# A change to a kernel

A Trainium2 kernel in raw Bass. Each change is traced through the code before it is run; then its result is given, and at the end why.

## The inputs

From the reference program:

~~~python
D_MODEL = 1024
BATCH = 1
SEQ = 128
DEPTH = 4
DEC_BATCH = 1
DEC_SEQ = 512
PAST_LEN = 256
GRID_W = 64
N_MIXERS = 3
N_POOL = (DEPTH + 2) // 3
N_HGRN = (DEPTH + 1) // 3
N_DIFF = DEPTH // 3
POOL_WINDOWS = (2, 4, 8, 16)
POOL_GROUP = D_MODEL // len(POOL_WINDOWS)
HGRN_EXPAND = 128
HGRN_HEADS = D_MODEL // HGRN_EXPAND
HGRN_DK = HGRN_EXPAND
HGRN_DV = D_MODEL // HGRN_HEADS
CHUNK = 32
DIFF_HEAD_DIM = 64
DIFF_HEADS = D_MODEL // (2 * DIFF_HEAD_DIM)
Q_BLOCK = 128
ROPE_BASE = 10000.0
D_FF = ((8 * D_MODEL // 3) + 127) // 128 * 128
CONV_W = 3
EPS = 1e-6
kernel_name = 'hybrid_diffusion_pool_hgrn2_diffattn_step'
F32 = jnp.float32
_drawn_inputs = setup_inputs
def setup_inputs(seed: int = 0) -> dict:
    key = jax.random.key(seed)
    ks = jax.random.split(key, 32)
    nrm = jax.random.normal
    d = D_MODEL
    return {
        'x_prompt': nrm(ks[0], (BATCH, SEQ, d), F32),
        'x_sample': nrm(ks[1], (DEC_BATCH, DEC_SEQ, d), F32),
        'state_hgrn': nrm(ks[2], (DEC_BATCH, N_HGRN, 2, HGRN_HEADS, HGRN_DK, HGRN_DV), F32),
        'cache_k': nrm(ks[3], (DEC_BATCH, N_DIFF, PAST_LEN, DIFF_HEADS, 2, DIFF_HEAD_DIM), F32),
        'cache_v': nrm(ks[4], (DEC_BATCH, N_DIFF, PAST_LEN, DIFF_HEADS, 2 * DIFF_HEAD_DIM), F32),
        'c': nrm(ks[5], (DEC_BATCH, d), F32),
        'c_ctx': nrm(ks[6], (d,), F32),
        'ada_w': nrm(ks[7], (DEPTH, d, 6 * d), F32) * (0.5 * d ** -0.5),
        'ada_b': nrm(ks[8], (DEPTH, 6 * d), F32) * 0.01,
        'norm1': 1.0 + 0.02 * nrm(ks[9], (DEPTH, d), F32),
        'norm2': 1.0 + 0.02 * nrm(ks[10], (DEPTH, d), F32),
        'final_norm': 1.0 + 0.02 * nrm(ks[11], (d,), F32),
        'pool_w': nrm(ks[12], (N_POOL, len(POOL_WINDOWS), POOL_GROUP, POOL_GROUP), F32) * POOL_GROUP ** -0.5,
        'pool_scale': 1.0 + 0.02 * nrm(ks[13], (N_POOL, d), F32),
        'hgrn_w_in': nrm(ks[14], (N_HGRN, d, 5 * d), F32) * d ** -0.5,
        'hgrn_lb': nrm(ks[15], (2, DEPTH, d), F32) * 0.5,
        'hgrn_norm': 1.0 + 0.02 * nrm(ks[16], (N_HGRN, HGRN_DV), F32),
        'hgrn_w_out': nrm(ks[17], (N_HGRN, d, d), F32) * d ** -0.5,
        'diff_w_in': nrm(ks[18], (N_DIFF, d, 3 * d), F32) * d ** -0.5,
        'diff_lambda': nrm(ks[19], (N_DIFF, 4, DIFF_HEAD_DIM), F32) * 0.1,
        'diff_subln': 1.0 + 0.02 * nrm(ks[20], (N_DIFF, 2 * DIFF_HEAD_DIM), F32),
        'diff_w_out': nrm(ks[21], (N_DIFF, d, d), F32) * d ** -0.5,
        'ffn_w_up': nrm(ks[22], (DEPTH, d, 2 * D_FF), F32) * d ** -0.5,
        'ffn_conv_w': nrm(ks[23], (DEPTH, CONV_W, CONV_W, 2 * D_FF), F32) * (1.0 / CONV_W),
        'ffn_conv_b': nrm(ks[24], (DEPTH, 2 * D_FF), F32) * 0.01,
        'ffn_w_down': nrm(ks[25], (DEPTH, D_FF, d), F32) * D_FF ** -0.5,
    }
def setup_inputs(seed=0):
    import zlib
    import numpy as np
    out = dict(_drawn_inputs(seed))
    spreads = {}
    factors = {'state_hgrn': 3.899,
     'norm2': 5.27,
     'final_norm': 7.848,
     'pool_scale': 6.048,
     'hgrn_norm': 33.468,
     'diff_lambda': 4.461,
     'diff_subln': 63.87,
     'ffn_conv_b': 8.0}
    for name, (base, spread) in spreads.items():
        noise = np.random.default_rng([zlib.crc32(name.encode()), seed]).standard_normal(out[name].shape)
        drawn = base * np.exp(spread * noise) if base else spread * noise
        out[name] = __import__('jax').numpy.asarray(drawn.astype(out[name].dtype))
    for name, factor in factors.items():
        out[name] = (out[name] * factor).astype(out[name].dtype)
    return out
~~~

## The kernel

This version passes the check below. Parts that the changes do not touch are left out, as marked.

~~~python
from contextlib import ExitStack
import math
import concourse.bass as bass
from concourse import mybir
F32 = mybir.dt.float32
F32R = mybir.dt.float32r
U32 = mybir.dt.uint32
ACT = mybir.ActivationFunctionType
ALU = mybir.AluOpType
AX = mybir.AxisListType
P = 128
D_MODEL = 1024
KT = D_MODEL // P
N_SAMPLE, N_PROMPT = 512, 128
T = N_SAMPLE + N_PROMPT
GRID_W = 64
ROWS = N_SAMPLE // GRID_W
DEPTH = 4
D_FF = ((8 * D_MODEL // 3) + 127) // 128 * 128
NPAIR = D_FF // P
HEADS = 8
LEVELS = 7
PAST = 256
EPS = 1e-6
KINDS = [i % 3 for i in range(DEPTH)]
CHUNKS_MOD = 48
RING_G = 10
SEGMENTS = [("up", 0, 10), ("down", 0, 8), ("up", 10, 8), ("down", 8, 4), ("up", 18, 2), ("up", 20, 2),
            ("down", 12, 6), ("down", 18, 4)]
RANGES = [(0, N_SAMPLE, 0), (N_SAMPLE, T, 1)]
BANK = 512
OUT = BANK - T // 2
HALVES = [(0, T // 2), (T // 2, T)]
SLOTS = 4
SCALE = 64 ** -0.5
MOD_AT = OUT + T
POOL_WINDOWS = (2, 4, 8, 16)
def tile_plan():
    plan = [("mod", 0, c, KT) for c in range(CHUNKS_MOD)]
    for layer, kind in enumerate(KINDS):
        mods = [("mod", layer + 1, c, KT) for c in range(CHUNKS_MOD)] if layer + 1 < DEPTH else []
        if kind == 1:
            for h in range(HEADS):
                plan += [("hgrn_in", layer, part * HEADS + h, KT) for part in (0, 3, 4, 1, 2)]
            plan += [("hgrn_out", layer, o, KT) for o in range(KT)]
        elif kind == 2:
            for h in range(HEADS):
                plan += [("diff_in", layer, part * HEADS + h, KT) for part in (0, 1, 2)]
            plan += [("diff_out", layer, o, KT) for o in range(KT)]
        for what, p0, n in SEGMENTS:
            if what == "up":
                for p in range(p0, p0 + n):
                    for index in (p, NPAIR + p):
                        plan += mods[:1] + [("up", layer, index, KT)]
                        mods = mods[1:]
            else:
                for o in range(KT):
                    if p0 + n == NPAIR and mods:
                        plan += mods[:1]
                        mods = mods[1:]
                    plan.append(("down", layer, (p0, n, o), n))
        assert not mods
    return plan
PLAN = tile_plan()
NTILES = len(PLAN)
NJOBS = sum(what != "mod" for what, *_ in PLAN)
def trunk(nc, dram):
    ctx = ExitStack()
    with ctx:
        def sb(name, shape, dt=F32):
            return ctx.enter_context(nc.sbuf_tensor(name, shape, dt))
        def sem(name):
            return ctx.enter_context(nc.semaphore(name))
# ... lines 74 to 79 left out
        w_lo = [sb(f"w_lo{j}", [P, KT * P], F32R) for j in range(SLOTS)]
        g_base = nc.sbuf_base
        g_hi = sb("g_hi", [P, RING_G, T], F32R)
        g_lo = sb("g_lo", [P, RING_G, T], F32R)
        sil_cond = sb("sil_cond", [P, KT * 2])
        cond = sb("cond", [P, KT, 4], F32R)
        mod = sb("mod", [P, 2, CHUNKS_MOD * 2])
        mod_b = sb("mod_b", [P, DEPTH, CHUNKS_MOD * 2])
        norms = sb("norms", [P, 2 * DEPTH + 1, KT * 2])
        mod_a = sb("mod_a", [P, KT * 2])
        norms_h = sb("norms_h", [P, 2])
        small = sb("small", [P, 32])
        ones_d = sb("ones_d", [P, P])
        ones_h = sb("ones_h", [P, P])
        ident = sb("ident", [P, P])
        unit = T * 4
        arena_base = nc.sbuf_base
        arena_size = 45 * 1024
        sb("arena", [P, arena_size // 4])
        U = T
        class Region:
            def __init__(self, name, spare=True):
                self.name, self.at, self.n = name, arena_base, 0
                self.spare = [g_base + 8 * unit, g_base + 9 * unit, g_base + 18 * unit, g_base + 19 * unit] if spare else []
            def __call__(self, what, elems, dt=F32):
                if self.spare and elems == U:
                    return nc.alloc_sbuf_tensor_at(f"{self.name}_{what}", [P, elems], dt, offset=self.spare.pop())
                a = nc.alloc_sbuf_tensor_at(f"{self.name}_{what}", [P, elems], dt, offset=self.at)
                self.at += elems * 4
                assert self.at <= arena_base + arena_size, (self.name, what, self.at - arena_base - arena_size)
                return a
        ffn = Region("ffn", spare=False)
        rstd = ffn("rstd", U)
        sq = [ffn("sq0", U), ffn("sq1", U)]
        hf = [ffn("hf0", U), ffn("hf1", U)]
        kept = ffn.at
        conv = ffn("conv", 2 * NPAIR * 10)
        acc_a, acc_v, sil = [[ffn(f"{what}{u}", U) for u in range(2)] for what in ("acc_a", "acc_v", "sil")]
        pool = Region("pool")
# ... lines 119 to 145 left out
        NK = N_SAMPLE + PAST
# ... lines 147 to 150 left out
        acc = [ctx.enter_context(nc.psum_tensor(f"acc{j}", [P, 1024], F32)) for j in range(SLOTS)]
# ... lines 152 to 155 left out
        hi_done, lo_done, job_done, job_used = sem("hi_done"), sem("lo_done"), sem("job_done"), sem("job_used")
# ... lines 157 to 162 left out
        mod_ready, mod_a_ready = sem("mod_ready"), sem("mod_a_ready")
# ... lines 164 to 180 left out
        y_ready, y_stored = sem("y_ready"), sem("y_stored")
        first, first_t, n = {}, {}, 0
        for t, (what, layer, index, nk) in enumerate(PLAN):
            if what != "mod":
                first.setdefault((what, layer), n)
                first_t.setdefault((what, layer), t)
                n += 1
        for layer in range(DEPTH):
            first_t["up", layer] -= layer + 1 < DEPTH
        POOL_LAYERS = [layer for layer in range(DEPTH) if KINDS[layer] == 0]
        pools = {layer: i for i, layer in enumerate(POOL_LAYERS)}
        mixer_loads, at = {}, 0
        for layer in range(DEPTH):
            at += 16 * (3, 2, 4)[KINDS[layer]]
            mixer_loads[layer] = at
        plain_norms = {2 * layer for layer in POOL_LAYERS}
        split_norms = [sum(1 for m in range(k) if m not in plain_norms) for k in range(2 * DEPTH + 2)]
        N_CONST = 6
        def x_updates(k):
            if k % 2 and KINDS[k // 2] == 0:
                return x_ready, KT * pools[k // 2]
            if k % 2:
                return job_used, first[("hgrn_out" if KINDS[k // 2] == 1 else "diff_out", k // 2)]
            layer = k // 2
            return job_used, first[("up", layer - 1)] + 2 * NPAIR + KT * (sum(what == "down" for what, *_ in SEGMENTS) - 1)
        wall, out_y = dram["wall"], dram["y"]
        def layer_parts():
            return [(layer, KINDS[layer]) for layer in range(DEPTH)]
        def segments(layer):
            n, t, k = first["up", layer], first_t["up", layer], (layer + 1) * CHUNKS_MOD
            for what, p0, count in SEGMENTS:
                mods = layer + 1 < DEPTH and (what == "up" or p0 + count == NPAIR)
                yield what, p0, count, n, t, mods, k
                jobs = 2 * count if what == "up" else KT
                n, t = n + jobs, t + jobs
                if mods:
                    t, k = t + (jobs if what == "up" else 4), k + jobs
        def loop(eng, iters, body):
            if iters == 1:
                body(0)
            else:
                with eng.Fori(0, iters) as i:
                    body(i)
        block = ctx.enter_context(nc.Block())
        @block.sync
        def _(sp):
# ... lines 227 to 229 left out
            sp.dma_start(mod_b[:], dram["ada_b"]).then_inc(bias_landed, 16)
            for dst, src in ((x[:], dram["x"]), (norms[:], dram["norms"]), (ones_d[:], dram["ones_d"]),
                             (ones_h[:], dram["ones_h"]), (ident[:], dram["ident"]), (norms_h[:], dram["norms_h"])):
                sp.dma_start(dst, src).then_inc(loaded, 16)
# ... lines 234 to 242 left out
        def _(pl):
            with pl.Fori(0, NTILES // SLOTS) as i:
                for j in range(SLOTS):
                    pl.wait_ge(hi_done, i * SLOTS + (j + 1))
                    nc.gpsimd.tensor_tensor(w_lo[j][:], w_raw[j][:], w_hi[j][:].bitcast(F32),
                                            ALU.subtract).then_inc(lo_done, 1)
        @block.tensor
        def _(pe):
            def product(out, terms, skip=False):
                for k, (a, b) in enumerate(terms):
                    mm = nc.tensor.matmul(out, a, b, start=(k == 0), stop=(k == len(terms) - 1), skip_group_check=skip)
                return mm
            def job(n, t, ps, j, nk, hi, lo, h_at=None):
                pe.wait_ge(lo_done, t + 1)
                if not (isinstance(n, int) and n < SLOTS):
                    pe.wait_ge(job_used, n - (SLOTS - 1))
                for c0, c1 in HALVES:
                    for k in range(nk):
# ... lines 261 to 265 left out
                        for u, (w, h) in enumerate(terms):
                            mm = nc.tensor.matmul(result[ps][:, c0:c1], w, h, start=(k == 0 and u == 0),
                                                  stop=(k == nk - 1 and u == 2))
                mm.then_inc(job_done, 1)
            def job_steps(n0, t0, a, b, depth, h_at=None):
                for step in range(a, b):
# ... lines 272 to 283 left out
                    if k == KT - 1:
                        mm.then_inc(job_done, 1)
            def mod_tile(t, j, ps, at=MOD_AT):
                pe.wait_ge(lo_done, t + 1)
                mm = product(acc[ps][:, at:at + 4], [(w[j][:, kt * P:(kt + 1) * P], cond[:, kt, :])
                                                             for kt in range(KT) for w in (w_hi, w_lo)])
                mm.then_inc(job_done, 1)
            def mod_tiles(i):
                for c in range(SLOTS):
                    if not (isinstance(i, int) and i == 0):
                        pe.wait_ge(mod_ready, i * SLOTS + (c - SLOTS + 1))
                    mod_tile(i * SLOTS + c, c, c)
            def norm(k, n_used):
                if n_used:
                    pe.wait_ge(job_used, n_used)
                for kt in range(KT):
                    pe.wait_ge(sq_done, KT * k + kt + 1)
                    for c0, c1 in HALVES:
                        mm = nc.tensor.matmul(result[0][:, c0:c1], ones_d[:], sq[kt % 2][:, c0:c1],
                                              start=(kt == 0), stop=(kt == KT - 1))
                    mm.then_inc(sq_used, 1)
            def head_norm(h0, ps):
                pe.wait_ge(osq_done, h0 + 1)
                for c0, c1, _ in RANGES:
                    mm = nc.tensor.matmul(ps[:, c0:c1], ones_h[:], sq[0][:, c0:c1], start=True, stop=True)
                mm.then_inc(oms_done, 1)
            def tokens(dst, src, tiles):
                for c in range(tiles):
                    mm = nc.tensor.transpose(dst[:, c * P:(c + 1) * P], src[:, c * P:(c + 1) * P], ident[:])
                return mm
            pe.wait_ge(silu_cond_done, 2)
            mod_tiles(0)
            with pe.Fori(1, CHUNKS_MOD // 8) as i:
                mod_tiles(i)
            pe.wait_ge(mod_ready, CHUNKS_MOD // 2)
            pe.wait_ge(loaded, 16 * N_CONST)
            hd = 0
            for layer, kind in layer_parts():
                n_used = first.get(("up", layer), 0) if kind == 0 else first[("hgrn_in" if kind == 1 else "diff_in", layer)]
                norm(2 * layer, n_used)
                if kind == 0:
                    pe.wait_ge(mixer_landed, mixer_loads[layer])
                    pe.wait_ge(sqrt_done, 2 * layer + 1)
                    for g in range(4):
                        if layer == 0 and g < 3:
                            for group in range(CHUNKS_MOD // 8 + 2 * g, CHUNKS_MOD // 8 + 2 * g + 2):
                                pe.wait_ge(mod_ready, SLOTS * group)
                                for c in range(SLOTS):
                                    mod_tile(SLOTS * group + c, c, 0, MOD_AT + 4 * c)
                        pe.wait_ge(pool_ready, KT * pools[layer] + 2 * g + 2)
                        for o in range(2):
                            u = 2 * g + o
                            j = 1 + u % 3
                            if u >= 3:
                                pe.wait_ge(x_ready, KT * pools[layer] + u - 2)
                            for c0, c1 in HALVES:
                                mm = product(result[j][:, c0:c1],
                                             [(pool_w[:, ((g * 2 + i) * 2 + o) * P:((g * 2 + i) * 2 + o + 1) * P],
                                               pool_d[:, 2 * g + i, c0:c1]) for i in range(2)])
                            mm.then_inc(pool_done, 1)
                elif kind == 1:
                    pe.wait_ge(mixer_landed, mixer_loads[layer])
                    n0, t0 = first[("hgrn_in", layer)], first_t[("hgrn_in", layer)]
                    job_steps(n0, t0, 0, 5 * KT, 2, KT * split_norms[2 * layer])
                    for h in range(HEADS):
                        def next_steps(point):
                            if h + 1 < HEADS:
                                job_steps(n0 + 5 * (h + 1), t0 + 5 * (h + 1), 4 * point, 4 * point + 4, 2)
# ... lines 352 to 355 left out
                        for level in range(LEVELS + 1):
# ... lines 357 to 365 left out
                            for c in range(5):
# ... lines 367 to 371 left out
                                def halves(t, half):
                                    return t[:, at].rearrange("p (b h m) -> p b h m", h=2, m=m)[:, :, half, :]
                                nc.tensor.matmul(halves(acc[s], 1), kf[:, at], halves(qf, 1), start=True, stop=True)
                                mm = nc.tensor.matmul(halves(acc[s], 0), kb[:, at], halves(qb, 0), start=True, stop=True)
# ... lines 376 to 409 left out
                    def scores_of(tile, kcache):
                        at = slice(tile * P, (tile + 1) * P)
                        for c in range(2):
                            rows = slice(64 * c, 64 * c + 64)
                            if tile < 4:
                                nc.tensor.matmul(acc[1 + c][:, 0:512], qr[rows, at], kr[rows, 0:512], start=True, stop=True)
                                mm = nc.tensor.matmul(acc[1 + c][:, 512:768], qr[rows, at], kcache[rows, :], start=True, stop=True)
                            else:
                                mm = nc.tensor.matmul(acc[1 + c][:, 0:P], qr[rows, at], kr[rows, at], start=True, stop=True)
                        mm.then_inc(sc_done, 1)
# ... lines 420 to 469 left out
                for what, p0, count, n, t, mods, k in segments(layer):
                    def body(i, what=what, p0=p0, count=count, n=n, t=t, mods=mods, begins=False):
                        per = 1 + mods
                        for j in range(SLOTS):
# ... lines 474 to 486 left out
                    if what == "up" and p0 == 0:
                        body(0, begins=True)
                        with pe.Fori(1, count // 2) as i:
                            body(i)
                    elif what == "up":
                        loop(pe, count // 2, body)
                    else:
                        pe.wait_ge(g_ready, g_at + p0 + count)
                        if mods:
                            body(0)
                            body(0, n=n + SLOTS, t=t + 2 * SLOTS, mods=False)
                        else:
                            loop(pe, 2, body)
            norm(2 * DEPTH, NJOBS)
        @block.scalar
        def _(act):
            steps = [0]
            def link(ins):
                ins.then_inc(act_step, 1)
                steps[0] += 1
                act.wait_ge(act_step, steps[0])
            def high(t, j):
                act.wait_ge(raw_landed[j], (t - j) * 4 + 16)
                if not (isinstance(t, int) and t < SLOTS):
                    act.wait_ge(job_done, t - (SLOTS - 1))
                nc.scalar.activation(w_hi[j][:], w_raw[j][:], ACT.Copy).then_inc(hi_done, 1)
            def ahead(t, j):
                if isinstance(t, int) and t + 3 >= NTILES:
                    return
                high(t + 3, (j + 3) % SLOTS)
            def ahead4(i, t):
                for j in range(SLOTS):
                    ahead(i * SLOTS + (t + j), j)
            def mixer_constants(layer):
                what = {0: ((inv, dram["inv"]), (pool_w, dram["pool_w"][pools.get(layer, 0)]),
                            (sg, dram["pool_scale"][pools.get(layer, 0)])),
                        1: ((masks, dram["masks"]), (lb_in, dram["lb"])),
                        2: ((cos, dram["cos"]), (sin, dram["sin"]), (turn, dram["turn"]), (lam_in, dram["lam"]))}[KINDS[layer]]
                for dst, src in what:
                    act.dma_start(dst[:], src).then_inc(mixer_landed, 16)
            def norm(k, plain):
                for kt in range(KT):
                    if k:
                        updated, before = x_updates(k)
                        act.wait_ge(updated, before + kt + 1)
                        if kt == 0:
                            act.wait_ge(h_full, KT * k)
                            if split_norms[k]:
                                act.wait_ge(h_ready, KT * split_norms[k])
                    if KT * k + kt >= 2:
                        act.wait_ge(sq_used, KT * k + kt - 1)
                    nc.scalar.activation(sq[kt % 2][:], x[:, kt, :], ACT.Square).then_inc(sq_done, 1)
                act.wait_ge(sq_used, KT * (k + 1))
                if k % 2 == 0 and k < 2 * DEPTH:
                    mixer_constants(k // 2)
                nc.scalar.activation(rstd[:], result[0], ACT.Sqrt, bias=EPS).then_inc(sqrt_done, 1)
                if k == 2 * DEPTH:
                    return
                layer, c0_b = k // 2, 24 * (k % 2)
                for kt in range(KT):
                    act.wait_ge(scaled, KT * k + kt + 1)
                    dst = pool_h[:, kt, :] if plain else h_hi[:, kt, :]
                    for c0, c1, row in RANGES:
                        b = 2 * (c0_b + kt) + row
                        ins = nc.scalar.activation(dst[:, c0:c1], sq[kt % 2][:, c0:c1], ACT.Identity,
                                                   bias=mod[:, layer % 2, b:b + 1])
                    ins.then_inc(h_full, 1)
            def head_norm(h0, src, ps, last, moved=False):
                act.wait_ge(*last)
                if h0:
                    act.wait_ge(o_ready, h0)
                nc.scalar.activation(sq[0][:], src[:, 0:T], ACT.Square).then_inc(osq_done, 1)
                if moved:
                    nc.scalar.activation(sq[1][:], src[:, 0:T], ACT.Copy).then_inc(o_moved, 1)
                act.wait_ge(oms_done, h0 + 1)
                nc.scalar.activation(rstd[:], ps[:, 0:T], ACT.Sqrt, bias=EPS).then_inc(osqrt_done, 1)
            def high_o(h0, h):
                act.wait_ge(o_full, h0 + 1)
                nc.scalar.activation(g_hi[:, h, :], sq[1][:], ACT.Copy).then_inc(o_rounded, 1)
            act.wait_ge(cond_landed, 16)
            nc.scalar.activation(sq[0][:, 0:2 * KT], sil_cond[:], ACT.Sigmoid).then_inc(act_step, 1)
            for j in range(3):
                high(j, j)
            act.wait_ge(silu_cond_done, 1)
            nc.scalar.activation(cond[:, :, 0:2], sil_cond[:].rearrange("p (k r) -> p k r", r=2), ACT.Copy).then_inc(act_step, 1)
            ahead4(0, 0)
            with act.Fori(1, CHUNKS_MOD // 8) as i:
                ahead4(i, 0)
            act.wait_ge(loaded, 16 * N_CONST)
            hd = 0
            for layer, kind in layer_parts():
                norm(2 * layer, kind == 0)
                if layer == 0:
                    with act.Fori(0, CHUNKS_MOD // 8) as i:
                        ahead4(i, CHUNKS_MOD // 2)
                if kind == 1:
                    n0, t0 = first[("hgrn_in", layer)], first_t[("hgrn_in", layer)]
                    act.wait_ge(lb_sem, 1)
                    nc.scalar.activation(lb_in[:], lb_in[:], ACT.Exp).then_inc(lb_sem, 1)
                    def project_head(h):
                        for part in range(5):
                            n, t = n0 + 5 * h + part, t0 + 5 * h + part
                            ahead(t, t % SLOTS)
                            if part in (1, 2, 4):
                                act.wait_ge(job_done, t + 1)
                                dst = {1: f_f, 2: f_b, 4: gates[h % 2]}[part]
                                if part == 1 and h:
                                    act.wait_ge(level_ready, (h - 1) * (LEVELS + 2) + 3)
                                nc.scalar.activation(dst[:], result[n % 2], ACT.Sigmoid).then_inc(sig_done, 1)
                    project_head(0)
                    for h in range(HEADS):
# ... lines 598 to 605 left out
                        hd += 1
                    t0 = first_t[("hgrn_out", layer)]
                    for o in range(KT):
                        ahead(t0 + o, (t0 + o) % SLOTS)
                elif kind == 2:
                    act.wait_ge(lam_sem, 1)
                    nc.scalar.activation(small[:, 2:4], small[:, 0:2], ACT.Exp).then_inc(lam_sem, 1)
                    n0, t0 = first[("diff_in", layer)], first_t[("diff_in", layer)]
                    qt = 0
                    for h in range(2):
# ... lines 616 to 619 left out
                    for h in range(HEADS):
# ... lines 621 to 624 left out
                        def exps(tile):
                            nk = NK if tile < 4 else P
                            act.wait_ge(mx_ready, 5 * h + tile + 1)
                            for c in range(2):
                                nc.scalar.activation(prob[c][:, 0:nk], acc[1 + c][:, 0:nk], ACT.Exp,
                                                     bias=small[:, 10 + c:11 + c], scale=SCALE,
                                                     accum_out=small[:, 12 + c:13 + c]).then_inc(exp_done, 1)
                        if h:
                            high_o(hd, h - 1)
# ... lines 634 to 658 left out
                for what, p0, count, n, t, mods, k in segments(layer):
                    per = 1 + mods
                    if what == "up":
                        def finish(d, side, slot):
                            if not (isinstance(d, int) and d < 2):
                                act.wait_ge(g_ready, d - 1)
                            nc.scalar.activation(sil[side][:], acc_a[side][:], ACT.Silu).then_inc(silu_done, 1)
                            act.wait_ge(gated, d + 1)
                            nc.scalar.activation(g_hi[:, slot, :], sil[side][:], ACT.Copy).then_inc(g_rounded, 1)
                        def body(i, fresh, n=n, t=t, p0=p0, per=per):
                            for pair in range(2):
                                p = i * 2 + (p0 + pair)
                                done = i * 2 + (g_at + p0 + pair)
                                for side in range(2):
                                    j = 2 * pair + side
                                    for u in range(per * j, per * j + per):
                                        tile = i * (SLOTS * per) + (t + u)
                                        ahead(tile, u % SLOTS)
                                    act.wait_ge(job_done, tile + 1)
                                    if not (isinstance(done, int) and done < 2):
                                        act.wait_ge(gated, done - 1)
# ... lines 680 to 692 left out
                        if layer == 0 and p0 == 0:
                            body(1, False)
                            start = 2
                        if count // 2 > start:
                            with act.Fori(start, count // 2) as i:
                                body(i, False)
                        if p0 != 18:
                            act.wait_ge(job_used, n + 2 * count - 1)
                            finish(g_at + p0 + count - 1, 1, (p0 + count - 1) % RING_G)
                    elif t + KT + 3 > NTILES:
                        for u in range(KT):
                            ahead(t + u, u % SLOTS)
                    else:
                        with act.Fori(0, 3 if mods else 2) as i:
                            ahead4(i, t)
            norm(2 * DEPTH, True)
            act.wait_ge(st_stored, 16 * HEADS)
            act.wait_ge(kv_stored, 32 * HEADS)
        @block.vector
        def _(dve):
            V = nc.vector
            steps = [0]
            def link(ins):
                ins.then_inc(dve_step, 1)
                steps[0] = steps[0] + 1
                dve.wait_ge(dve_step, steps[0])
            def linked_loop(iters, per, body, start=0):
                base = steps[0]
                if iters - start == 1:
                    body(start)
                    assert steps[0] == base + per
                    return
                with dve.Fori(start, iters) as i:
                    steps[0] = i * per + (base - start * per)
                    body(i)
                steps[0] = base + per * (iters - start)
            def mod_tile(k, ps, layer, at=MOD_AT):
                c = (k - layer * CHUNKS_MOD) * 2
                out = mod[:, layer % 2, bass.ds(c, 2)]
                link(V.tensor_tensor(out, acc[ps][:, at:at + 2], mod_b[:, layer, bass.ds(c, 2)], ALU.add))
                V.tensor_tensor(out, acc[ps][:, at + 2:at + 4], out, ALU.add).then_inc(mod_ready, 1)
            def norm(k, plain):
                layer = k // 2
                if k < 2 * DEPTH:
                    dve.wait_ge(mod_ready, (layer + 1) * CHUNKS_MOD if k else CHUNKS_MOD // 2)
                    s0 = 2 * (24 * (k % 2) + 8)
                    V.scalar_tensor_tensor(out=mod_a[:], in0=mod[:, layer % 2, s0:s0 + 2 * KT], scalar=1.0,
                                           in1=norms[:, k, :], op0=ALU.add, op1=ALU.mult).then_inc(mod_a_ready, 1)
                    dve.wait_ge(mod_a_ready, k + 1)
                dve.wait_ge(sqrt_done, k + 1)
                V.reciprocal(rstd[:], rstd[:]).then_inc(rstd_done, 1)
                dve.wait_ge(rstd_done, k + 1)
                for kt in range(KT):
                    if k == 2 * DEPTH:
                        V.scalar_tensor_tensor(out=pool_h[:, kt, :], in0=x[:, kt, :], scalar=norms[:, k, 2 * kt:2 * kt + 1],
                                               in1=rstd[:], op0=ALU.mult, op1=ALU.mult).then_inc(y_ready, 1)
                        continue
                    if kt >= 2 and plain:
                        dve.wait_ge(h_full, KT * k + kt - 1)
                    elif kt >= 2:
                        dve.wait_ge(h_ready, KT * split_norms[k] + kt - 1)
                    for c0, c1, row in RANGES:
                        ins = V.scalar_tensor_tensor(out=sq[kt % 2][:, c0:c1], in0=x[:, kt, c0:c1],
                                                     scalar=mod_a[:, 2 * kt + row:2 * kt + row + 1],
                                                     in1=rstd[:, c0:c1], op0=ALU.mult, op1=ALU.mult)
                    ins.then_inc(scaled, 1)
                    if not plain and kt >= 1:
                        low_h(k, kt - 1)
                if k < 2 * DEPTH and not plain:
                    low_h(k, KT - 1)
            def low_h(k, kt):
                dve.wait_ge(h_full, KT * k + kt + 1)
                layer, c0_b = k // 2, 24 * (k % 2)
                for c0, c1, row in RANGES:
                    b = 2 * (c0_b + kt) + row
                    ins = V.scalar_tensor_tensor(out=h_lo[:, kt, c0:c1], in0=sq[kt % 2][:, c0:c1],
                                                 scalar=mod[:, layer % 2, b:b + 1], in1=h_hi[:, kt, c0:c1].bitcast(F32),
                                                 op0=ALU.add, op1=ALU.subtract)
                ins.then_inc(h_ready, 1)
            def add_x(o, src, scalars, at):
                for c0, c1, row in RANGES:
                    ins = V.scalar_tensor_tensor(out=x[:, o, c0:c1], in0=src[:, c0:c1],
                                                 scalar=scalars[:, bass.ds(at + row, 1)],
                                                 in1=x[:, o, c0:c1], op0=ALU.mult, op1=ALU.add)
                return ins
            def project(n, t, layer):
                for o in range(KT):
                    dve.wait_ge(job_done, t + o + 1)
                    add_x(o, result[(n + o) % SLOTS], mod[:, layer % 2, :], 2 * (16 + o)).then_inc(job_used, 1)
            def head_norm(h0, src, gain, gated_by):
                dve.wait_ge(osqrt_done, h0 + 1)
                link(V.reciprocal(rstd[:], rstd[:]))
                link(V.tensor_tensor(sq[1][:], src[:, 0:T], rstd[:], ALU.mult))
                if gated_by is not None:
                    V.scalar_tensor_tensor(out=sq[1][:], in0=sq[1][:], scalar=gain, in1=gated_by[:],
                                           op0=ALU.mult, op1=ALU.mult).then_inc(o_full, 1)
                else:
                    V.tensor_scalar(sq[1][:], sq[1][:], gain, None, ALU.mult).then_inc(o_full, 1)
            def low_o(h0, h):
                dve.wait_ge(o_rounded, h0 + 1)
                V.tensor_tensor(g_lo[:, h, :], sq[1][:], g_hi[:, h, :].bitcast(F32), ALU.subtract).then_inc(o_ready, 1)
# ... lines 794 to 801 left out
                for l in range(DEPTH):
                    ins = V.tensor_tensor(by_layer[l], by_layer[l], top, ALU.subtract)
                ins.then_inc(lb_sem, 1)
                dve.wait_ge(lb_sem, 2)
                link(V.tensor_tensor(rest, by_layer[0], by_layer[1], ALU.add))
                for l in range(2, DEPTH):
                    link(V.tensor_tensor(rest, rest, by_layer[l], ALU.add))
                link(V.reciprocal(rest, rest))
                for l in range(2, layer + 1):
                    link(V.tensor_tensor(by_layer[1], by_layer[1], by_layer[l], ALU.add))
                link(V.tensor_tensor(top, by_layer[1], rest, ALU.mult))
                link(V.tensor_scalar(lb[:, 2 * KT:4 * KT], lb[:, 0:2 * KT], -1.0, 1.0, ALU.mult, ALU.add))
            link(V.memset(small[:], 0.0))
            dve.wait_ge(act_step, 1)
            V.tensor_tensor(sil_cond[:], sil_cond[:], sq[0][:, 0:2 * KT], ALU.mult).then_inc(silu_cond_done, 1)
            dve.wait_ge(act_step, 2)
            V.tensor_tensor(cond[:, :, 2:4], sil_cond[:].rearrange("p (k r) -> p k r", r=2), cond[:, :, 0:2].bitcast(F32),
                            ALU.subtract).then_inc(silu_cond_done, 1)
            def mod_tiles(i):
                for c in range(SLOTS):
                    dve.wait_ge(job_done, i * SLOTS + (c + 1))
                    mod_tile(i * SLOTS + c, c, 0)
            dve.wait_ge(bias_landed, 16)
            linked_loop(CHUNKS_MOD // 8, 4, mod_tiles)
            dve.wait_ge(loaded, 16 * N_CONST)
            hd = 0
            for layer, kind in layer_parts():
                norm(2 * layer, kind == 0)
                if kind == 0:
                    dve.wait_ge(mixer_landed, mixer_loads[layer])
                    link(V.tensor_tensor(sg[:], sg[:], mod[:, layer % 2, 32:48], ALU.mult))
                    for b in box_v:
                        link(V.memset(b[:], 0.0))
                    for kt in range(KT):
# ... lines 836 to 838 left out
                        H = [b[:].rearrange("p (r c) -> p r c", c=80) for b in box_h]
                        B = [b[:].rearrange("p (r c) -> p r c", c=GRID_W) for b in box_v]
# ... lines 841 to 874 left out
                        offs, src, s = (0, 160), 0, 1
                        lo_c, hi_c = 8 - w // 2, 136 - w // 2
                        while s < w:
                            end = hi_c + w - 2 * s
                            a, b = offs[src], offs[1 - src]
                            link(V.tensor_tensor(box_h[1][:, b + lo_c:b + end], box_h[1][:, a + lo_c:a + end],
                                                 box_h[1][:, a + lo_c + s:a + end + s], ALU.add))
                            src, s = 1 - src, 2 * s
                        a = offs[src]
                        link(V.tensor_tensor(box_m[:, N_SAMPLE:T], box_h[1][:, a + lo_c:a + hi_c],
                                             inv[:, g * T + N_SAMPLE:(g + 1) * T], ALU.mult))
                        V.tensor_tensor(pool_d[:, kt, :], box_m[:], pool_h[:, kt, :], ALU.subtract).then_inc(pool_ready, 1)
                        if layer == 0:
                            for group in {0: (0,), 1: (1,), 2: (2,), 3: (3,), 5: (4, 5)}.get(kt, ()):
                                group += CHUNKS_MOD // 8
                                dve.wait_ge(job_done, SLOTS * (group + 1))
                                for c in range(SLOTS):
                                    mod_tile(SLOTS * group + c, 0, 0, MOD_AT + 4 * c)
                        for u in {3: (0, 1), 5: (2, 3), 7: (4, 5, 6, 7)}.get(kt, ()):
                            dve.wait_ge(pool_done, KT * pools[layer] + u + 1)
                            add_x(u, result[1 + u % 3], sg, 2 * u).then_inc(x_ready, 1)
                elif kind == 1:
                    n0, t0 = first[("hgrn_in", layer)], first_t[("hgrn_in", layer)]
                    dve.wait_ge(mixer_landed, mixer_loads[layer])
                    lower_bounds(layer)
                    def take(h, part):
                        n, t = n0 + 5 * h + part, t0 + 5 * h + part
                        ps = result[n % 2]
                        if part == 0:
                            dve.wait_ge(job_done, t + 1)
                            if h:
                                dve.wait_ge(level_done, (h - 1) * (LEVELS + 1) + 1)
# ... lines 907 to 912 left out
                        elif part == 3:
                            dve.wait_ge(job_done, t + 1)
                            V.tensor_copy(v_t[:], ps).then_inc(job_used, 1)
                        else:
                            dve.wait_ge(sig_done, 3 * h + 3)
                            V.tensor_tensor(gates[h % 2][:], ps, gates[h % 2][:], ALU.mult).then_inc(job_used, 1)
                    def begin(h):
                        dve.wait_ge(job_used, n0 + 5 * (h + 1))
                        link(V.tensor_scalar(kf[:], f_f[:], -1.0, 1.0, ALU.mult, ALU.add))
                        link(V.tensor_scalar(kb[:], f_b[:], -1.0, 1.0, ALU.mult, ALU.add))
                        V.tensor_tensor(k_sum[:], kf[:], kb[:], ALU.add).then_inc(level_ready, 1)
                        if h:
                            dve.wait_ge(o_done, h)
                        link(V.tensor_tensor(qf[:], q[:], f_f[:], ALU.mult))
                        V.tensor_tensor(qb[:], q[:], f_b[:], ALU.mult).then_inc(level_ready, 1)
# ... lines 928 to 950 left out
                            def halves(t, half):
                                return t[:, 0:T].rearrange("p (b h m) -> p b h m", h=2, m=m)[:, :, half, :]
                            def total(t, half):
                                return t.rearrange("p (b h) -> p b h", h=2)[:, :, half:half + 1]
# ... lines 955 to 999 left out
                else:
# ... lines 1001 to 1003 left out
                    for u in range(2):
                        a = 128 * u
                        link(V.tensor_tensor(lam_in[:, a:a + 64], lam_in[:, a:a + 64], lam_in[:, a + 64:a + 128], ALU.mult))
                        link(V.tensor_reduce(small[:, u:u + 1], lam_in[:, a:a + 64], AX.X, ALU.add))
                    V.tensor_scalar(small[:, 7:8], small[:, 0:1], 1.0, None, ALU.mult).then_inc(lam_sem, 1)
                    dve.wait_ge(lam_sem, 2)
                    link(V.tensor_tensor(small[:, 4:5], small[:, 3:4], small[:, 2:3], ALU.subtract))
# ... lines 1011 to 1013 left out
                    def take(h, part):
                        dve.wait_ge(job_done, t0 + 3 * h + part + 1)
                        V.tensor_copy((dq, dk, dv_t)[part][:], result[0]).then_inc(job_used, 1)
                    def maxima(tile):
                        nk = NK if tile < 4 else P
                        dve.wait_ge(sc_done, 5 * h + tile + 1)
                        V.tensor_reduce(small[:, 8:9], acc[1][:, 0:nk], AX.X, ALU.max)
                        link(V.tensor_reduce(small[:, 9:10], acc[2][:, 0:nk], AX.X, ALU.max))
                        V.tensor_scalar(small[:, 10:12], small[:, 8:10], -SCALE, None, ALU.mult).then_inc(mx_ready, 1)
                    for part in range(3):
                        take(0, part)
# ... lines 1025 to 1071 left out
                for what, p0, count, n, t, mods, k in segments(layer):
                    if what == "up":
                        def gate(d, side, used):
                            dve.wait_ge(job_used, used)
                            dve.wait_ge(silu_done, d + 1)
                            V.tensor_tensor(sil[side][:], sil[side][:], acc_v[side][:], ALU.mult).then_inc(gated, 1)
                        def low_g(d, side, slot):
                            dve.wait_ge(g_rounded, d + 1)
                            V.tensor_tensor(g_lo[:, slot, :], sil[side][:], g_hi[:, slot, :].bitcast(F32),
                                            ALU.subtract).then_inc(g_ready, 1)
                        def body(i, fresh, n=n, p0=p0, mods=mods, k=k):
                            for pair in range(2):
                                p = i * 2 + (p0 + pair)
# ... lines 1085 to 1135 left out
                    else:
                        def body(i, n=n, t=t, mods=mods, k=k):
                            for j in range(SLOTS):
                                if mods:
                                    dve.wait_ge(job_done, t + 2 * j + 2)
                                    mod_tile(k + j, j, layer + 1)
                                else:
                                    dve.wait_ge(job_done, i * SLOTS + (t + j + 1))
                                for c0, c1, row in RANGES:
                                    ins = V.scalar_tensor_tensor(out=x[:, i * 4 + j, c0:c1], in0=result[j][:, c0:c1],
                                                                 scalar=mod[:, layer % 2, bass.ds(i * 8 + (2 * (40 + j) + row), 1)],
                                                                 in1=x[:, i * 4 + j, c0:c1], op0=ALU.mult, op1=ALU.add)
                                ins.then_inc(job_used, 1)
# ... lines 1149 to 1156 left out
def kernel(**inputs):
# ... lines 1158 to 1161 left out
    def chan(v):
        return np.moveaxis(v.reshape(*v.shape[:-1], -1, P), -1, 0)
    def tiles(w):
        k, n = w.shape
        return w.reshape(k // P, P, n // P, P).transpose(2, 1, 0, 3).reshape(n // P, P, -1)
    f32 = np.float32
    weights = {}
    for layer, kind in enumerate(KINDS):
# ... lines 1170 to 1175 left out
        weights["up", layer] = tiles(a["ffn_w_up"][layer])
        weights["down", layer] = tiles(a["ffn_w_down"][layer])
        weights["mod", layer] = tiles(a["ada_w"][layer])
    wall = np.zeros((NTILES, P, KT * P), f32)
    for n, (what, layer, index, nk) in enumerate(PLAN):
# ... lines 1181 to 1207 left out
    def sizes(n, w):
        i = np.arange(n)
        return np.clip(i + w // 2, 0, n) - np.clip(i - w // 2, 0, n)
# ... lines 1211 to 1239 left out
    dram = {k: nc.dram_tensor(f"in_{k}", v.shape, F32, kind="ExternalInput").ap() for k, v in data.items()}
    dram |= {k: nc.dram_tensor(f"out_{k}", v, F32, kind="ExternalOutput").ap() for k, v in outs.items()}
# ... lines 1242 to 1249 left out
~~~

## The check

Each version is built for the chip and then run in the instruction-level simulator with its race detector on. The run must end, and the outputs must be finite and agree with the reference within bounds. A version can fail by a data race, a semaphore race, a deadlock, NaN or inf, wrong values, a read of memory that it has not written, or a refusal by the build. The simulator fills memory that was never written with NaN and refuses most reads of bytes that still belong to an earlier tile.

## Change 1, to the kernel above

~~~diff
--- before.py
+++ after.py
@@ -35,10 +35,20 @@
 SCALE = 64 ** -0.5
 MOD_AT = OUT + T
 POOL_WINDOWS = (2, 4, 8, 16)
+def mods_in_ffn(layer):
+    if layer + 1 == DEPTH:
+        return 0
+    return CHUNKS_MOD if KINDS[layer + 1] else CHUNKS_MOD // 2
+def has_mods(layer, what, p0, n):
+    if mods_in_ffn(layer) == CHUNKS_MOD:
+        return what == "up" or p0 + n == NPAIR
+    return mods_in_ffn(layer) > 0 and (p0 == 0 and what == "up" or p0 + n == NPAIR)
 def tile_plan():
-    plan = [("mod", 0, c, KT) for c in range(CHUNKS_MOD)]
+    plan = [("mod", 0, c, KT) for c in range(CHUNKS_MOD // 2)]
     for layer, kind in enumerate(KINDS):
-        mods = [("mod", layer + 1, c, KT) for c in range(CHUNKS_MOD)] if layer + 1 < DEPTH else []
+        if kind == 0:
+            plan += [("mod", layer, c, KT) for c in range(CHUNKS_MOD // 2, CHUNKS_MOD)]
+        mods = [("mod", layer + 1, c, KT) for c in range(mods_in_ffn(layer))]
         if kind == 1:
             for h in range(HEADS):
                 plan += [("hgrn_in", layer, part * HEADS + h, KT) for part in (0, 3, 4, 1, 2)]
@@ -51,13 +61,13 @@
             if what == "up":
                 for p in range(p0, p0 + n):
                     for index in (p, NPAIR + p):
-                        plan += mods[:1] + [("up", layer, index, KT)]
-                        mods = mods[1:]
+                        if has_mods(layer, what, p0, n):
+                            plan.append(mods.pop(0))
+                        plan.append(("up", layer, index, KT))
             else:
                 for o in range(KT):
-                    if p0 + n == NPAIR and mods:
-                        plan += mods[:1]
-                        mods = mods[1:]
+                    if has_mods(layer, what, p0, n) and mods:
+                        plan.append(mods.pop(0))
                     plan.append(("down", layer, (p0, n, o), n))
         assert not mods
     return plan
@@ -89,6 +99,7 @@
         mod_a = sb("mod_a", [P, KT * 2])
         norms_h = sb("norms_h", [P, 2])
         small = sb("small", [P, 32])
+        warm = small[:, 20:32]
         ones_d = sb("ones_d", [P, P])
         ones_h = sb("ones_h", [P, P])
         ident = sb("ident", [P, P])
@@ -203,13 +214,15 @@
                 return job_used, first[("hgrn_out" if KINDS[k // 2] == 1 else "diff_out", k // 2)]
             layer = k // 2
             return job_used, first[("up", layer - 1)] + 2 * NPAIR + KT * (sum(what == "down" for what, *_ in SEGMENTS) - 1)
+        def late_mods(layer):
+            return first_t["up", layer] - CHUNKS_MOD // 2
         wall, out_y = dram["wall"], dram["y"]
         def layer_parts():
             return [(layer, KINDS[layer]) for layer in range(DEPTH)]
         def segments(layer):
             n, t, k = first["up", layer], first_t["up", layer], (layer + 1) * CHUNKS_MOD
             for what, p0, count in SEGMENTS:
-                mods = layer + 1 < DEPTH and (what == "up" or p0 + count == NPAIR)
+                mods = has_mods(layer, what, p0, count)
                 yield what, p0, count, n, t, mods, k
                 jobs = 2 * count if what == "up" else KT
                 n, t = n + jobs, t + jobs
@@ -325,11 +338,11 @@
                     pe.wait_ge(mixer_landed, mixer_loads[layer])
                     pe.wait_ge(sqrt_done, 2 * layer + 1)
                     for g in range(4):
-                        if layer == 0 and g < 3:
-                            for group in range(CHUNKS_MOD // 8 + 2 * g, CHUNKS_MOD // 8 + 2 * g + 2):
-                                pe.wait_ge(mod_ready, SLOTS * group)
+                        if g < 3:
+                            for group in (2 * g, 2 * g + 1):
+                                pe.wait_ge(mod_ready, layer * CHUNKS_MOD + CHUNKS_MOD // 2 + SLOTS * group)
                                 for c in range(SLOTS):
-                                    mod_tile(SLOTS * group + c, c, 0, MOD_AT + 4 * c)
+                                    mod_tile(late_mods(layer) + SLOTS * group + c, c, 0, MOD_AT + 4 * c)
                         pe.wait_ge(pool_ready, KT * pools[layer] + 2 * g + 2)
                         for o in range(2):
                             u = 2 * g + o
@@ -528,11 +541,12 @@
                 for kt in range(KT):
                     if k:
                         updated, before = x_updates(k)
-                        act.wait_ge(updated, before + kt + 1)
                         if kt == 0:
                             act.wait_ge(h_full, KT * k)
                             if split_norms[k]:
                                 act.wait_ge(h_ready, KT * split_norms[k])
+                            nc.scalar.activation(warm[:, k:k + 1], ones_d[:, 0:1], ACT.Sqrt)
+                        act.wait_ge(updated, before + kt + 1)
                     if KT * k + kt >= 2:
                         act.wait_ge(sq_used, KT * k + kt - 1)
                     nc.scalar.activation(sq[kt % 2][:], x[:, kt, :], ACT.Square).then_inc(sq_done, 1)
@@ -576,9 +590,9 @@
             hd = 0
             for layer, kind in layer_parts():
                 norm(2 * layer, kind == 0)
-                if layer == 0:
+                if kind == 0:
                     with act.Fori(0, CHUNKS_MOD // 8) as i:
-                        ahead4(i, CHUNKS_MOD // 2)
+                        ahead4(i, late_mods(layer))
                 if kind == 1:
                     n0, t0 = first[("hgrn_in", layer)], first_t[("hgrn_in", layer)]
                     act.wait_ge(lb_sem, 1)
@@ -734,7 +748,7 @@
             def norm(k, plain):
                 layer = k // 2
                 if k < 2 * DEPTH:
-                    dve.wait_ge(mod_ready, (layer + 1) * CHUNKS_MOD if k else CHUNKS_MOD // 2)
+                    dve.wait_ge(mod_ready, (layer + 1) * CHUNKS_MOD - (CHUNKS_MOD // 2 if plain else 0))
                     s0 = 2 * (24 * (k % 2) + 8)
                     V.scalar_tensor_tensor(out=mod_a[:], in0=mod[:, layer % 2, s0:s0 + 2 * KT], scalar=1.0,
                                            in1=norms[:, k, :], op0=ALU.add, op1=ALU.mult).then_inc(mod_a_ready, 1)
@@ -811,7 +825,7 @@
                     link(V.tensor_tensor(by_layer[1], by_layer[1], by_layer[l], ALU.add))
                 link(V.tensor_tensor(top, by_layer[1], rest, ALU.mult))
                 link(V.tensor_scalar(lb[:, 2 * KT:4 * KT], lb[:, 0:2 * KT], -1.0, 1.0, ALU.mult, ALU.add))
-            link(V.memset(small[:], 0.0))
+            link(V.memset(small[:, 0:20], 0.0))
             dve.wait_ge(act_step, 1)
             V.tensor_tensor(sil_cond[:], sil_cond[:], sq[0][:, 0:2 * KT], ALU.mult).then_inc(silu_cond_done, 1)
             dve.wait_ge(act_step, 2)
@@ -884,12 +898,10 @@
                         link(V.tensor_tensor(box_m[:, N_SAMPLE:T], box_h[1][:, a + lo_c:a + hi_c],
                                              inv[:, g * T + N_SAMPLE:(g + 1) * T], ALU.mult))
                         V.tensor_tensor(pool_d[:, kt, :], box_m[:], pool_h[:, kt, :], ALU.subtract).then_inc(pool_ready, 1)
-                        if layer == 0:
-                            for group in {0: (0,), 1: (1,), 2: (2,), 3: (3,), 5: (4, 5)}.get(kt, ()):
-                                group += CHUNKS_MOD // 8
-                                dve.wait_ge(job_done, SLOTS * (group + 1))
-                                for c in range(SLOTS):
-                                    mod_tile(SLOTS * group + c, 0, 0, MOD_AT + 4 * c)
+                        for group in {0: (0,), 1: (1,), 2: (2,), 3: (3,), 5: (4, 5)}.get(kt, ()):
+                            dve.wait_ge(job_done, late_mods(layer) + SLOTS * (group + 1))
+                            for c in range(SLOTS):
+                                mod_tile(layer * CHUNKS_MOD + CHUNKS_MOD // 2 + SLOTS * group + c, 0, layer, MOD_AT + 4 * c)
                         for u in {3: (0, 1), 5: (2, 3), 7: (4, 5, 6, 7)}.get(kt, ()):
                             dve.wait_ge(pool_done, KT * pools[layer] + u + 1)
                             add_x(u, result[1 + u % 3], sg, 2 * u).then_inc(x_ready, 1)
~~~

### Trace

**Step 1. Hunks in order.**
- `mods_in_ffn`, `has_mods`: new predicates saying how many modulation tiles sit in a layer's FFN and in which segments.
- `tile_plan`: half a set of mods first, 24 more ahead of each pool layer's FFN, the rest placed by `has_mods`.
- `warm`: view of `small[:, 20:32]`.
- `late_mods`, `segments`: tile index of the 24 late mods; the `mods` flag now comes from `has_mods`.
- PE pool branch: late mod tiles for every pool layer, in `acc[0]` at `MOD_AT + 4 * c`, with waits on `mod_ready`.
- ACT `norm`: an extra Sqrt into `warm`, and the `updated` wait moved below it.
- ACT layer loop: six `ahead4` trips for each pool layer.
- DVE `norm`: the `mod_ready` threshold; the memset shortened to columns 0 to 19; the late mods read in each pool layer.

**Step 2. The predicates, with numbers.** `D_FF` is 2816, so `NPAIR` is 22, and `KINDS` is 0, 1, 2, 0. `mods_in_ffn` gives 48, 48, 24, 0 for layers 0 to 3. For layers 0 and 1, `has_mods` is true for all up segments (20+16+4+4 = 44 jobs) and for `("down", 18, 4)`, where four tiles remain. That is 48, which agrees with the old flag. For layer 3 it is false everywhere. Layer 2 uses the third line, `(p0 == 0 and what == "up" or p0 + n == NPAIR)`. The `and` binds first, so the second alternative does not ask about `what`.

**Step 3. Which layer 2 segments match?** `("up", 0, 10)` matches by the first alternative. `("up", 10, 8)` sums to 18 and `("up", 18, 2)` to 20: false. `("up", 20, 2)` sums to 22: true. `("down", 12, 6)` sums to 18: false. `("down", 18, 4)` sums to 22: true. The plan pops 20 tiles in the first segment and 4 in `("up", 20, 2)`, which empties the list. At the last down segment, `if has_mods(layer, what, p0, n) and mods` is false because the list is empty, so only eight down tiles enter the plan. `assert not mods` holds, so the build does not object here.

**Step 4. What do the engines believe about that segment?** `segments` has no test for an empty list: `mods = has_mods(layer, what, p0, count)` is true. Let T be its first tile. The plan holds down tiles at T to T+7 and the late mods of layer 3 at T+8 to T+31, since `late_mods(3)` is `first_t["up", 3] - 24` = T+8 (layer 3 gets no decrement).
- PE takes `body(0)` and then `body(0, n=n + SLOTS, t=t + 2 * SLOTS, mods=False)`, which is 12 tiles, T to T+11. The body is partly left out, but DVE's matching wait, `t + 2 * j + 2`, shows a mod and a job alternating.
- DVE runs `mod_tile(k + j, j, layer + 1)` with k = 144+24 = 168, four times, so `mod_ready` gains four.
- ACT runs `Fori(0, 3 if mods else 2)`, which is 12 highs, T+3 to T+14.

The first "mod" product is made with down weights, and the first down job is made with tile T+1, which the plan gives to output 1. The values added to `x` are already wrong. The three engines agree on 12 tiles, so the shown waits do not hang inside this segment.

**Step 5. Counters on entering layer 3.** `mod_ready` should be 3·48+24 = 168, but it reaches 172. `job_done` should be T+8, but it reaches T+12. ACT has rounded through T+14 where T+10 was due. Later thresholds are computed from the plan, so they are four too low.

**Step 6. Late mods on PE and DVE in layer 3, first trips.** PE at g = 0, group 0, waits for `mod_ready` 3·48+24+0 = 168 and writes `acc[0]` columns 832 to 847. Group 1 waits for 172. In a correct count, 172 would mean that DVE had read group 0. Here the four stray increments already supply it, so PE writes the same columns again. DVE at `kt` = 0 waits for `job_done` at T+8+4 = T+12, already reached at the end of the down segment, and then reads `acc[0][:, at:at + 2]`.

Does another wait order these? PE earlier waits for `sqrt_done` 7, and DVE's norm waits for the same increment, which precedes both. `pool_ready` is first awaited by PE after group 1. DVE's `pool_done` first matters at `kt` = 3, after the read. `lo_done` comes from Pool, which does not wait on DVE in the printed lines. Nothing orders PE's writes of groups 0 and 1 against DVE's reads in that bank. The PSUM page of the Trainium skill says that a TensorE write and a VectorE access to the same bank and quadrant at once raise a collision, with no arbitration. This is a race from the wait structure, and not only an unlucky timing.

**Step 7. The ACT side.** `ahead4(i, late_mods(layer))` starts with tiles T+11 to T+14, already rounded in step 4. Its `raw_landed` and `job_done` thresholds were all met on the first pass, so `w_hi[j]` is rewritten without waiting for its current users. `hi_done` then stands four ahead, and Pool's `pl.wait_ge(hi_done, i * SLOTS + (j + 1))` no longer proves that its tile is rounded. This is a second conflict, on `w_hi` between ACT and Pool. SP's reload waits are left out, so nothing is claimed for `w_raw`.

**Step 8. Remaining places.**
- `warm`: norm k from 1 to 8 writes columns 21 to 28 of `small`, and the printed uses stop at 19. `ones_d` is covered by `act.wait_ge(loaded, 16 * N_CONST)`. The output is finite and no printed line reads it.
- Moved `updated` wait: it still stands before the Square that reads `x`. The preceding `h_full` and `h_ready` waits count the earlier norm's work, so the move adds no cycle.
- DVE `norm` thresholds: 24 at k=0, 48 at k=1, 168 at k=6, 192 at k=7. They would be right with a right count. At k=7 the stray four bring the count to 192 early, but DVE itself makes those increments, and its `link` waits at `kt` = 6 and 7 come after its late reads and before that norm.
- Layer 0: `late_mods(0)` is 24, and the PE and DVE thresholds reduce to the former ones.

**Step 9. Could it hang first?** The surplus satisfies `ge` waits early and starves none of the printed ones. No closed wait cycle appears before the accesses of step 6. A pure value failure would show only in the final comparison, after the detector has met the unordered PSUM accesses.

**Step 10. Forecast.** The extra match on `("up", 20, 2)` moves four mods, while `segments` still promises them at `("down", 18, 4)`. Wrong values follow with certainty, but the race on `acc[0]` in layer 3, with the `w_hi` conflict beside it, should be reported first. A hang through left-out lines is less likely. The expected failure is a data race.

Verdict before the run: it fails with a data race (chance of passing: 3 in 100).

### Result

The version failed with a data race.

~~~text
RaceCondition: Single-core race (core 0)
READ(w_lo0) without proper synchronization with prior op WRITE(w_lo0) which is Pool instruction #606, but this READ is only synchronized with Pool instructions through #604.
Prior Instruction I-197 :  PL TensorTensor wait:S[hi_done]>=R[Pool_tmp_194] out=[dt.float32r@w_lo0_set:[[1024, 128], [1, 1024]]] in=[dt.float32@w_raw0_set:[[1024, 128], [1, 1024]], dt.float32@w_hi0_set:[[1024, 128], [1, 1024]]] op=AluOpType.subtract  update:S[lo_done]++1
Current Instruction I-13548 :  PE Matmult out=[dt.float32@acc0_set+832:[[1024, 128], [1, 4]]] in=[dt.float32r@cond_set:[[32, 128], [1, 4]], dt.float32r@w_lo0_set:[[1024, 128], [1, 128]]] start_tensor_calc=False stop_tensor_calc=False tile_size=(128, 128) tile_position=(0, 0) 
~~~

## Trying a fix

Steps 3, 4 and 7 found it: `has_mods` also matches `("up", 20, 2)`. PE's `w_lo0` read into `acc0+832` is a modulation product, likely a late one, unsynchronized with Pool #606. The repair must limit the second alternative to down, matching `tile_plan` and `segments`.

~~~diff
--- before.py
+++ after.py
@@ -43,5 +43,5 @@
     if mods_in_ffn(layer) == CHUNKS_MOD:
         return what == "up" or p0 + n == NPAIR
-    return mods_in_ffn(layer) > 0 and (p0 == 0 and what == "up" or p0 + n == NPAIR)
+    return mods_in_ffn(layer) > 0 and (p0 == 0 and what == "up" or what == "down" and p0 + n == NPAIR)
 def tile_plan():
     plan = [("mod", 0, c, KT) for c in range(CHUNKS_MOD // 2)]
~~~

Layer 2 now places 20 modulation tiles in `("up", 0, 10)` and four in `("down", 18, 4)`, twelve tiles in all there, as every engine counts. `mod_ready` enters layer 3 at 168 and `late_mods(3)` is 476, equal to `job_done`. The remaining risk is in left-out FFN lines, which now meet up segments without mods in layer 2; layer 3 already exercises that form, so passing is likely. Chance of passing: 88 in 100.

The patched version passed the check.

The run confirms that plan and engines agree on layer 2's four last modulation tiles. It did not run the patched version on a chip. The patch cures the fault and gives nothing up. "The repair must limit the second alternative to down" is too strict: limiting it to up would also give layer 2 the same 24 modulation tiles in plan and `segments`. Step 7 found the `w_hi` conflict, not one on `w_lo`. The product "likely a late one" stays an inference.

## Why change 1 failed

Each weight slot is rewritten on the strength of counts, so planned and consumed tiles must be equal. Before the change, one condition, 44 jobs and four outputs, gave 48 mods in plan and `segments` alike, and ACT's wait `t - (SLOTS - 1)` kept Pool behind PE's reads.

The results on a chip would be wrong too (not run): the down jobs are made with the wrong tiles, the first with tile T+1, and their values are added to `x`.

The trace in hindsight. The forecast was right. Steps 3 to 5 decided it.

Step 10 is false in saying that "the race on `acc[0]` in layer 3, with the `w_hi` conflict beside it, should be reported first". The message names `w_lo0`, written by Pool and read by PE. Step 6 examined the late group's PSUM writes and missed its weight slot. PE likely starts that group again at tile 476, whose wait, `lo_done` at 477, is long met. ACT's `high(480, 0)` needs, besides its load, only `job_done` 477, which the first use of tile 476 gave, so Pool may already have written tile 480 there. The message does not name the tiles.

The `acc[0]` and `w_hi` conflicts were not reported. Both come from the same surplus of four, which the patched version does not have. Step 4 inferred the alternation in PE's left-out body from DVE's waits. The result shows the ordering fault reported before any value comparison.

To carry over. When a predicate chooses where planned tiles go and each engine recounts them from it, evaluate it on every segment and compare planned with consumed tiles. Where the consumers run ahead, check which ring slots the next absolute tile index reads again.
